# A change to a kernel

A Trainium2 kernel in raw Bass. Each change is traced through the code before it is run; then its result is given, and at the end why.

## The inputs

From the reference program:

~~~python
D_MODEL = 1024
BATCH = 1
SEQ = 512
DEPTH = 2
GRID_W = 64
CTX_LEN = 256
HEAD_DIM = 64
GQA_Q_HEADS = 8
GQA_KV_HEADS = 2
GQA_GROUP = GQA_Q_HEADS // GQA_KV_HEADS
DIFF_HEADS = 4
DIFF_V_DIM = 2 * HEAD_DIM
CONV_CH = 512
CONV_WIDTH = 31
D_FF = -(-8 * D_MODEL // (3 * 256)) * 256
Q_BLOCK = 128
ROPE_THETA = 10000.0
EPS = 1e-6
ATTN_SCALE = HEAD_DIM ** -0.5
GQA_Q_W = GQA_Q_HEADS * HEAD_DIM
GQA_KV_W = GQA_KV_HEADS * HEAD_DIM
DIFF_QK_W = DIFF_HEADS * 2 * HEAD_DIM
DIFF_V_W = DIFF_HEADS * DIFF_V_DIM
CONV_IN_W = 2 * CONV_CH
IN_WIDTHS = (GQA_Q_W, GQA_KV_W, GQA_KV_W, DIFF_QK_W, DIFF_QK_W, DIFF_V_W, CONV_IN_W)
D_IN = sum(IN_WIDTHS)
IN_OFFSETS = tuple(int(v) for v in np.cumsum(IN_WIDTHS)[:-1])
N_BRANCH = 3
kernel_name = "hybrid_gqa_diffattn_conformer_prefix_dit"
~~~

The reference program's inputs, by name, type and shape:

~~~text
x: float32 [1, 512, 1024]
c: float32 [1, 1024]
ctx: float32 [1, 256, 1024]
c_ctx: float32 [1024]
w_mod: float32 [2, 1024, 6144]
b_mod: float32 [2, 6144]
g_norm1: float32 [2, 1024]
w_in: float32 [2, 1024, 3328]
w_gate: float32 [2, 1024, 3072]
b_gate: float32 [2, 3072]
g_q_gqa: float32 [2, 64]
g_k_gqa: float32 [2, 64]
g_q_diff: float32 [2, 64]
g_k_diff: float32 [2, 64]
lambda_q1: float32 [2, 64]
lambda_k1: float32 [2, 64]
lambda_q2: float32 [2, 64]
lambda_k2: float32 [2, 64]
g_subln: float32 [2, 128]
w_dw: float32 [2, 31, 512]
b_dw: float32 [2, 512]
g_conv_ln: float32 [2, 512]
b_conv_ln: float32 [2, 512]
w_a: float32 [2, 512, 1024]
w_b: float32 [2, 512, 1024]
w_c: float32 [2, 512, 1024]
w_out: float32 [2, 1024, 1024]
g_norm2: float32 [2, 1024]
w_ffn_in: float32 [2, 1024, 5632]
w_ffn_out: float32 [2, 2816, 1024]
~~~

## The kernel

This version passes the check below. Parts that the changes do not touch are left out, as marked.

~~~python
from contextlib import ExitStack, contextmanager
import math
import numpy as np
import concourse.bass as bass
from concourse import mybir
F32 = mybir.dt.float32
F32R = mybir.dt.float32r
ALU = mybir.AluOpType
ACT = mybir.ActivationFunctionType
AX_X = mybir.AxisListType.X
P = 128
D = 1024
# ... lines 13 to 15 left out
TOK = LAT + CTX
# ... lines 17 to 21 left out
CC = CONV_CH // P
# ... lines 23 to 28 left out
FILL = {
    (0, "gate"): [8, 4, 4, 8, 4, 4, 8, 4, 4, 8, 4, 4],
    (1, "gate"): [4, 4, 4, 4, 4, 4, 4, 4],
# ... lines 32 to 37 left out
SECOND = [[1, 3, 3, 1, 1, 3, 3, 1, 2, 3, 3, 2], [1, 1, 3, 1, 1, 3, 2, 0]]
IN_TILES = 26
GROUPS = [[(0, 4), (4, 4), (8, 4), (12, 4), (16, 4), (20, 2)], [(0, 8), (8, 8), (16, 6)]]
SLOTS, STAGES = 3, 2
KEEP_BUSY = [(0, 0), (2, 5), (6, 5), (2, 4)]
OPS = ("A11", "S3", "A12", "S1", "S2", "A22", "S4")
OPERANDS = ("B11", "T3", "B21", "T1", "T2", "T4", "B22")
ROLES = "acadbcd"
VECTOR_LOWS = (0, 1, 3)
def plain(l, g):
    return 0 if l == 0 and g else GROUPS[l][g][1]
EARLY = 4
AHEAD = [(1, 2, 3), (1, 2, 3, 4)]
LIGHT = [(0, 2), (0, 0), (0, 2), (5, 0)]
HEAD_TAPS = [{7: [(0, 0), (0, 0), (0, 0), (0, 3), (0, 3), (0, 6)]},
             {4: LIGHT, 5: LIGHT, 6: LIGHT, 7: [(0, 3), (0, 3), (0, 2), (0, 4)]}]
MERGE_TAPS = [[1] * 4 + [9] * 12, [1] * 4 + [7] * 9 + [6] * 3]
MOD_GROUP = 256
MOD_GROUPS = 6 * D // MOD_GROUP
MOD_FIRST = 2 * D // MOD_GROUP
SH1, SC1, GT1, SH2, SC2, GT2 = range(6)
# ... lines 59 to 68 stand in the diff
SOON_SLOTS = [3, 4]
V_C = 0
V_BMOD = V_C + KC * 2
V_G = V_BMOD + DEPTH * 6 * KC * 2
V_BGATE = V_G + DEPTH * 2 * KC * 2
V_GQK = V_BGATE + DEPTH * 24
V_GSUB = V_GQK + DEPTH * 4
V_BDW = V_GSUB + DEPTH
V_GLN = V_BDW + DEPTH * CC
V_BLN = V_GLN + DEPTH * CC
V_LAM = V_BLN + DEPTH * CC
VECS = V_LAM + DEPTH * 4 * HEAD
K_COS, K_SIN, K_ONES, K_BLOCK, K_ID = 0, LAT, 2 * LAT, 2 * LAT + P, 2 * LAT + 2 * P
CONSTS = 2 * LAT + 3 * P
class Counts:
    def __init__(self, banks):
        self.n, self.loops, self.banks = {}, [], banks
    def at(self, name, off=0):
        v = self.n.get(name, 0) + off
        for i, per in self.loops:
            if per.get(name):
                v = i * per[name] + v
        return v
    def pair(self, name, off=0):
        return self.banks[name][self.n.get(name, 0) + off]
    def step(self, name, k=1):
        self.n[name] = self.n.get(name, 0) + k
# ... lines 96 to 103 left out
def merge_order(l):
    half = lambda q, here=True: [("mod", q, None)] if l == 0 and here else []
    order = [("gate", 0, j) for j in range(EARLY)]
    for b in range(2):
        for j in range(KC):
            here = b == 0 and j >= EARLY
            order += half(0, here) + ([("gate", b, j)] if b or j >= EARLY else [])
            order += half(1, here) + [("branch", b, j)]
    order += [("gate", 2, j) for j in AHEAD[l]] + [("gate", 2, 0)]
    for j in range(KC):
        order += ([("gate", 2, j)] if j and j not in AHEAD[l] else []) + [("branch", 2, j)]
    return order
def weight_tiles(upto=None):
    w = []
    for l in range(DEPTH):
        w += [KC * P] * 26
        if l == upto:
# ... lines 121 to 123 left out
        for g, (_, n) in enumerate(GROUPS[l]):
            w += [KC * P] * (2 * plain(l, g)) + [0] * (7 * (n - plain(l, g)) // 2) + [n * P] * KC
# ... lines 126 to 128 left out
def feature_pairs():
    out = []
    for l in range(DEPTH):
        at = len(weight_tiles(l)) + len(merge_order(l)) + KC
        for g, (k0, n) in enumerate(GROUPS[l]):
            at += 2 * plain(l, g)
            out += [(l, g, k0 + plain(l, g) + i, 2 * at + 7 * i) for i in range(n - plain(l, g))]
            at += 7 * (n - plain(l, g)) // 2 + KC
    return out
def merge_tiles(l, b, j):
    order = merge_order(l)
    last = order.index(("branch", b, j))
    first = max([i + 1 for i in range(last) if order[i][0] == "branch"], default=EARLY)
    start = len(weight_tiles(l))
    return start + first, start + last
def near_tiles(l):
    return merge_tiles(l, 0, 0)[1] + SLOTS, merge_tiles(l, 1, KC - 1)[1] + 1
# ... lines 146 to 149 left out
def build(nc, xT, vecs, consts, wdw, w_mod, w_in, w_gate, w_br, w_out, w_fi, w_fo, out):
    x_next = nc.dram_tensor("x_next", (P, KC, LAT), F32).ap()
    with ExitStack() as ctx:
# ... lines 153 to 155 left out
        def S(name):
            if name not in sems:
                sems[name] = ctx.enter_context(nc.semaphore("s_" + name))
            return sems[name]
        with nc.sbuf_tensor("UNDERF", [P, 4 * KC * TOK - 2 * MOD_FIRST * KC * P], F32), \
                nc.sbuf_tensor("FIRST", [P, 2 * MOD_FIRST, KC * P], F32) as FIRST:
            pass
        with nc.sbuf_tensor("UNDER", [P, 2 * KC * TOK], F32), nc.sbuf_tensor("SOONB", [P, 2 * KC * TOK], F32) as SOONB:
            pass
        H = sb("H", [P, 2, KC, TOK], F32R)
        RB = sb("RB", [P, 2 * KC * TOK], F32R)
        WHI = sb("WHI", [P, SLOTS, KC * P], F32R)
        WLO = sb("WLO", [P, SLOTS, KC * P], F32R)
        STG = sb("STG", [P, STAGES, KC * P], F32)
        with nc.sbuf_tensor("UNDERX", [P, 4 * TOK], F32), nc.sbuf_tensor("XP", [P, 2 * 6 * 256], F32R) as XP:
            pass
        X = sb("X", [P, KC, TOK], F32)
        M = sb("M", [P, KC * TOK], F32)
        with nc.sbuf_tensor("UT", [P, CC * UW], F32R) as UT:
            pass
        U = sb("U", [P, CC * UW], F32)
        G = sb("G", [P, TOK], F32)
# ... lines 178 to 184 left out
        SCX = sb("SCX", [P, 4 * KC + P - 4], F32R)
# ... lines 186 to 195 left out
        QB = RB[:, 0:4 * TOK].rearrange("p (b s t) -> p b s t", b=2, s=2)
        KB = RB[:, 4 * TOK:8 * TOK].rearrange("p (b s t) -> p b s t", b=2, s=2)
        VB = RB[:, 8 * TOK:12 * TOK].rearrange("p (b s k d) -> p b s k d", b=2, s=2, k=6)
        PT = RB[:, 12 * TOK:16 * TOK].rearrange("p (s k q) -> p s k q", s=2, k=6)
        PTS = [[PT[:, s] for s in range(2)],
# ... lines 201 to 203 left out
        VGM = RB[:, 8 * TOK:10 * TOK].rearrange("p (k m c) -> p k m c", k=6, m=2)
# ... lines 205 to 209 left out
        MM = M[:, 0:KC * TOK].rearrange("p (k t) -> p k t", k=KC)
# ... lines 211 to 216 left out
        SCW = v4(K, K_COS, KC, 32)
# ... lines 218 to 234 left out
        aux = [ps("aux0", 512), ps("aux1", 512)]
# ... lines 236 to 238 left out
        def ranges(l, wide):
            if l == 0:
                return [(0, 384), (384, 384)]
            return [(0, LAT), (LAT, CTX)] if wide else [(0, LAT)]
# ... lines 243 to 254 left out
        kind_of = lambda j: "gqa" if j < 4 else "diff" if j < HEADS else "gate"
# ... lines 256 to 259 left out
        def next_tiles(l, j):
            wide, slim = ranges(l, True), ranges(l, False)
            if j == HEADS:
                return [(f"m{i}", slim) for i in range(EARLY)]
            return ([("q", slim), ("a", slim)] if j < 4 else
                    [("k", wide), ("q", slim), ("v", wide), ("g", slim)])
        def slot_steps(l, j):
            return SECOND[l] if j == 1 else FILL[l, kind_of(j)]
        def slot_ends(l, j):
            fill, done, out, total = slot_steps(l, j), 0, [], OPENING[l] if j == 1 else 0
            ends = [(name, r, r == len(rngs) - 1) for name, rngs in next_tiles(l, j) for r in range(len(rngs))]
# ... lines 271 to 297 left out
        def raw_steps():
            out = []
            for g in range(len(GROUPS[0])):
                out += [("up", (g, f), RAW_UP[f]) for f in range(plain(0, g))]
                out += [("pair", (g, i), n) for i, n in enumerate(RAW_PAIR[g])]
                out += [("down", (g, j), RAW_DOWN[g][j]) for j in range(KC)]
# ... lines 304 to 323 left out
        def down_banks(g, j):
            kind = "acc" if j % 2 else "aux"
            return [(kind, *banks[kind][at[("down", g, j), i]], at[("down", g, j), i]) for i in range(nr(0))]
# ... lines 327 to 352 left out
        at = {}
        half_end = []
# ... lines 355 to 359 left out
        first_pair = [min([p for p, q in enumerate(pair_list) if q[0] == l], default=None) for l in range(DEPTH)]
        def pairs_of(l, g):
            return [p for p, q in enumerate(pair_list) if q[:2] == (l, g)]
# ... lines 363 to 367 left out
        def half_slot(t, x):
            return t[:, x // 2 % SLOTS, x % 2 * 512:x % 2 * 512 + 512]
        def turn_of(p):
            return 1 - (p - pairs_of(*pair_list[p][0:2])[0]) % 2
# ... lines 372 to 381 left out
        BANK = {"a": sco[0][:, 0:512], "b": sco[0][:, 512:1024], "c": sco[1][:, 0:512], "d": sco[1][:, 512:1024]}
        HALF = TOK // 2
        BR4 = RB[:, 0:8 * TOK].rearrange("p (s k t) -> p s k t", s=2, k=4)
# ... lines 385 to 406 left out
        def _(sp):
            c = Counts(banks)
            def tile(src, n):
                t = c.at("tile")
                i = load_no[t]
                s = i % STAGES
                for h, (a, w) in enumerate(halves(n)):
                    if i >= STAGES:
                        before = loads[i - STAGES]
                        sp.wait_ge(S("w_split"), made(before, h))
                        if h == 0 and tile_width[before] < tile_width[t]:
                            sp.wait_ge(S("w_split"), made(before, 1))
                    sp.dma_start(STG[:, s, a:a + w], src[:, a:a + w]).then_inc(S(f"w_load{s}_{h}"), 16)
                c.step("tile")
# ... lines 421 to 447 left out
            def pair_load(p):
                l, g, f, _ = pair_list[p]
                before = [v for v in range(p) if turn_of(v) == turn_of(p)]
                for n in range(4):
                    if n == 0 and before:
                        lows_made(before[-1])
                    if turn_of(p) == 0 and p == pairs_of(l, g)[1]:
                        t = next(v for v in reversed(loads) if v < c.at("tile") and load_no[v] % STAGES == n // 2)
                        sp.wait_ge(S("w_split"), made(t, 1))
                    elif n == 0 and turn_of(p) and not before:
# ... lines 458 to 460 left out
            def raws_for(*step, upto=RAWS):
                if step[0] == 0:
                    for i in list(raws(*step))[c.at("raw") - raws(*step).start:upto]:
                        raw(i)
                        c.step("raw")
# ... lines 466 to 479 left out
            for l in range(DEPTH):
# ... lines 481 to 492 left out
                for kind, b, j in merge_order(l):
# ... lines 494 to 496 left out
                    elif kind == "gate":
# ... lines 498 to 515 left out
                    else:
                        sp.dma_start(X[:, ks, 0:LAT], x_next[:, ks, :]).then_inc(S(f"x_back{j}"), 16)
                for g, (k0, n) in enumerate(GROUPS[l]):
                    for f in range(plain(l, g)):
                        for s in range(2):
                            tile(w_fi[l, f * 2 + (2 * k0 + s)], KC * P)
                            if l == 0 and (f, s) == (2, 1):
                                raws_for(l, "up", g, 1, upto=2)
                            elif l == 0 and (f, s) == (3, 0):
                                raws_for(l, "up", g, 1)
                            elif l == 0 and (f, s) == (3, 1):
                                raws_for(l, "up", g, 2, upto=1)
                    pairs, after = pairs_of(l, g), pairs_of(l, g + 1)
                    for i, p in enumerate(pairs[2:]):
                        pair_load(p)
                        raws_for(l, "pair", g, 1 + i)
                    c.step("tile", 7 * len(pairs) // 2)
                    for j in range(KC):
                        if j < STAGES and pairs:
                            lows_made(pairs[-1])
                        if j == 3 and after:
# ... lines 537 to 543 stand in the diff
                            raws_for(l, "down", g, j - 2)
                    if l == 0:
                        raws_for(l, "down", g, KC - 2)
                        raws_for(l, "down", g, KC - 1)
                    if after:
                        pair_load(after[1])
                        raws_for(l, "pair", g + 1, 0)
                        if len(after) == 2:
                            raws_for(l, "pair", g + 1, 1)
                if l == 0:
                    low, value = low_ready(len(pair_list) - 1, OPS.index("S2"))
                    sp.wait_ge(S(low), value)
                    sp.wait_ge(S("s_add"), 4 * len(pair_list))
                    sp.dma_start(K[:, 0:K_ONES], consts[:, 0:K_ONES]).then_inc(S("angles"), 16)
            for j in range(KC):
                sp.wait_ge(S("x_out"), j + 1)
                sp.dma_start(out[:, j, :], X[:, j, 0:LAT]).then_inc(S("stored"), 16)
            sp.wait_ge(S("stored"), 16 * KC)
        @block.gpsimd
        def _(pool):
            c = Counts(banks)
            def split(n):
                t = c.at("tile")
                s, g = t % SLOTS, load_no[t] % STAGES
                for h, (a, w) in enumerate(halves(n)):
                    pool.wait_ge(S("w_hi"), 2 * t + h + 1)
                    nc.gpsimd.tensor_tensor(WLO[:, s, a:a + w], STG[:, g, a:a + w], WHI[:, s, a:a + w].bitcast(F32),
                                            ALU.subtract).then_inc(S("w_split"), 1)
                c.step("tile")
            def pair_split(p):
                for i, name in enumerate(OPS):
                    if i in VECTOR_LOWS:
                        continue
                    x = pair_list[p][3] + i
                    pool.wait_ge(S("w_hi"), x + 1)
                    nc.gpsimd.tensor_tensor(half_slot(WLO, x), pair_store(p, RAW_PLACE[name]), half_slot(WHI, x).bitcast(F32),
# ... lines 580 to 587 left out
            def attention(l):
                items = attention_items(l)
                for _ in range(len(weight_tiles(l)) - 26 + 4 + SLOTS - c.at("tile")):
# ... lines 591 to 609 left out
            for l in range(DEPTH):
                for t in range(4 + SLOTS if l == 0 else 4):
# ... lines 612 to 620 left out
                for kind, _, _ in merge_order(l)[c.at("tile") - len(weight_tiles(l)):]:
                    if lo <= c.at("tile") < hi:
                        c.step("tile")
                        continue
# ... lines 625 to 630 left out
                for g, (k0, n) in enumerate(GROUPS[l]):
                    for f in range(plain(l, g)):
                        for s in range(2):
                            split(KC * P)
                    for p in pairs_of(l, g):
                        pair_split(p)
                    c.step("tile", 7 * len(pairs_of(l, g)) // 2)
# ... lines 638 to 640 left out
        def _(pe):
# ... lines 642 to 652 left out
            def close_acc(mm, b):
                mm.then_inc(S("acc_full"), 1)
# ... lines 655 to 657 left out
            def open_aux(more=0):
                b = c.at("aux", more) % 2
                n = opened["aux"][b]
                opened["aux"][b] = n + 1
                pe.wait_ge(S(f"aux_free{b}"), n + 1)
                return aux[b]
            def close_aux(mm):
                mm.then_inc(S("aux_full"), 1)
                b = c.at("aux") % 2
                banks["aux"].append((b, opened["aux"][b] - 1))
                c.step("aux")
# ... lines 669 to 672 left out
            def product(dst, lh, ll, rh, rl, first, last, again=False):
                nc.tensor.matmul(dst, lh, rh, start=first, stop=False, skip_group_check=again)
                nc.tensor.matmul(dst, lh, rl, start=False, stop=False, skip_group_check=again)
                return nc.tensor.matmul(dst, ll, rh, start=False, stop=last, skip_group_check=again)
            def wait_half(h):
                pe.wait_ge(S("w_split"), made(c.at("tile"), h))
            def feature_pair(p):
                l, g, f, x = pair_list[p]
                w = HALF
                for i in range(7):
                    if i == 0 and p:
                        pe.wait_ge(S("mix_read"), mix_read(p - 1, "g"))
                    elif i == 1 and p:
                        pe.wait_ge(S("mix_made"), mix_made(p - 1, "c21"))
                    elif i == 2:
                        pe.wait_ge(S("mix_read"), mix_read(p, "y"))
                    elif i == 3 and p:
                        pe.wait_ge(S("mix_made"), mix_made(p - 1, "c12"))
                    elif i == 4 and p:
                        pe.wait_ge(S("mix_made"), mix_made(p - 1, "u"))
                    elif i == 5:
                        pe.wait_ge(S("mix_read"), mix_read(p, "z"))
                    elif i == 6:
                        pe.wait_ge(S("mix_made"), mix_made(p, "v"))
                    name = OPERANDS[i]
                    if p == pairs_of(l, g)[0] and i in (0, 1, 3, 4):
                        pe.wait_ge(S("col_sum"), sum(v < (g, 0) for v in TURN_DOWN))
# ... lines 700 to 703 left out
                    hi_, lo_ = half_slot(WHI, x + i), half_slot(WLO, x + i)
                    first = i in (0, 1, 3, 4)
                    for k in range(4):
                        mm = product(BANK[ROLES[i]][:, 0:w], hi_[:, k * P:(k + 1) * P], lo_[:, k * P:(k + 1) * P],
                                     operand(name, 0)[:, k, :], operand(name, 1)[:, k, :], first and k == 0, k == 3, not first)
                    mm.then_inc(S("mix_full"), 1)
                    half_end.append(("mix_full", 7 * p + i + 1))
            def tile(kn, moving, rngs, ready=None, again=None, between=None, name=None, where=None, gate=False):
                s = c.at("tile") % SLOTS
                where = where or (len(rngs) - 1, kn // 2)
                for n, (a, w) in enumerate(rngs):
                    dst = open_aux() if gate else open_acc()
                    for k in range(kn):
                        if n == 0 and k in (0, kn // 2):
                            wait_half(k // (kn // 2))
                        if ready and n == 0:
                            pe.wait_ge(S(ready[0]), ready[1] + k + 1)
                        if again and n == 1:
                            pe.wait_ge(S(again[0]), again[1] + k + 1)
                        if between and (n, k) == where:
                            between()
                        mm = product(dst[:, 0:w], WHI[:, s, k * P:(k + 1) * P], WLO[:, s, k * P:(k + 1) * P],
                                     moving(0, k)[:, a:a + w], moving(1, k)[:, a:a + w], k == 0, k == kn - 1)
                    at[name, n] = c.at("aux" if gate else "acc")
                    if gate:
                        close_aux(mm)
# ... lines 730 to 735 stand in the diff
                dsts = [open_acc() for _ in rngs]
                odsts = [open_aux(n) for n in range(len(others))]
                keep_busy(dsts[0], busy)
                for step in range(KC + lag):
                    for run, group in ahead.get(step, ()):
                        run(group)
                    for n, k in enumerate((step, step - lag)):
                        if not 0 <= k < KC:
                            continue
                        if k in (0, KC // 2):
                            pe.wait_ge(S("w_split"), made(t + n, k // (KC // 2)))
                        if n == 0:
                            pe.wait_ge(S(sem), ready + k + 1)
                        s = (t + n) % SLOTS
                        for i, (dst, (a, w)) in enumerate(zip(odsts, others) if n else zip(dsts, rngs)):
                            mm = product(dst[:, 0:w], WHI[:, s, k * P:(k + 1) * P], WLO[:, s, k * P:(k + 1) * P],
                                         H[:, 0, k, a:a + w], H[:, 1, k, a:a + w], k == 0, k == KC - 1)
                            if k == KC - 1 and n == 0:
                                at[name, i] = c.at("acc")
                                close_acc(mm, acc.index(dst))
                            elif k == KC - 1:
                                at[other, i] = c.at("aux")
                                close_aux(mm)
                half_end.extend([("acc_full", c.at("acc") + 1)] * 2)
                half_end.extend([("aux_full", c.at("aux"))] * 2)
# ... lines 761 to 765 left out
            def gate_tile(l, b, j, between=None, where=None):
                tile(KC, normed, ranges(l, False), between=between, where=where, name=(l, b, j, "gate"), gate=True)
            def branch_tile(l, b, j, between=None):
                tile(CC, lambda s, k: PAIR[:, HOME[4 * (b % 2) + k], s, :], ranges(l, False), name=(l, b, j, "br"),
                     ready=("bsplit", 8 * l + 4 * b) if b < 2 else ("c_split", CC * l), between=between)
# ... lines 771 to 773 left out
            def turn_pending():
                while c.at("turn") < c.at("mod"):
# ... lines 776 to 783 left out
            def tile_chunks(name, rngs):
                s = c.at("tile") % SLOTS
                for n, (a, w) in enumerate(rngs):
                    dst = open_acc()
                    for k in range(KC):
                        if n == 0 and k in (0, KC // 2):
                            wait_half(k // (KC // 2))
                        mm = product(dst[:, 0:w], WHI[:, s, k * P:(k + 1) * P], WLO[:, s, k * P:(k + 1) * P],
                                     H[:, 0, k, a:a + w], H[:, 1, k, a:a + w], k == 0, k == KC - 1)
                        if k == KC - 1:
                            at[name, n] = c.at("acc")
                            close_acc(mm, acc.index(dst))
                            if n == len(rngs) - 1:
                                half_end.extend([("acc_full", c.at("acc") + 1)] * 2)
                                c.step("tile")
                        yield
            def mod_half(q):
# ... lines 801 to 803 left out
                s = c.at("tile") % SLOTS
                row = 512 * (g % 2)
                for k in range(4):
                    if k % 2 == 0:
                        wait_half(k // 2)
                    for w in (WHI, WLO):
                        mm = nc.tensor.matmul(sco[0][:, row:row + MOD_GROUP], SCX[:, 4 * (4 * q + k):4 * (4 * q + k) + P],
                                              w[:, s, k * MOD_GROUP:(k + 1) * MOD_GROUP],
                                              start=(q == k == 0 and w is WHI), stop=(q == 1 and k == 3 and w is WLO))
                mm.then_inc(S("mod_full"), 1)
                mod_halves.step("mod")
                half_end.extend([("mod_full", mod_halves.at("mod") + 1)] * 2)
                c.step("tile")
                c.step("mod", q)
            def turn_mod():
                g = c.at("turn")
                c.step("turn")
# ... lines 821 to 826 left out
            def turn_soon(n):
                pe.wait_ge(S("soon_w"), 2 * KC * (n + 1))
                if n == 0:
                    pe.wait_ge(S("mod_sum"), 1 + c.at("turn"))
# ... lines 831 to 836 left out
            def turn_cols(n, behind=None):
                pe.wait_ge(S("gv"), 2 * KC * (n + 1))
                if n:
                    pe.wait_ge(S("col_sum"), n)
                if behind is not None:
                    pe.wait_ge(S("mix_made"), mix_made(behind, "c12"))
                    pe.wait_ge(S("mix_read"), mix_read(behind, "g"))
                for s in range(STREAMS[n]):
                    for k in range(KC):
                        t = nc.tensor.transpose(sco[s][:, k * P:(k + 1) * P], GV[n][s][:, k * P:(k + 1) * P], IDENT)
                t.then_inc(S("col_full"), 1)
            def head_sums(p, n, name, uses, kind="acc"):
                pe.wait_ge(S("xsw"), squared(name[0], name[2], name[1], n))
                for i, (a, w) in enumerate(sum_parts(n)):
                    at[name, i] = c.at("aux")
                    close_aux(nc.tensor.matmul(open_aux()[:, 0:w], BLOCK, XS[:, p, a:a + w], start=True, stop=True))
            def turn_v(name, uses):
                wait_free("acc", *uses)
                for i in range(2):
                    dst = open_aux()
# ... lines 857 to 859 left out
                    close_aux(t)
            def scores(l, g, j, q, k0):
# ... lines 862 to 865 left out
                for a, w, o in ([(0, LAT, 0), (LAT, CTX, LAT)] if k0 == 0 else [(LAT, CTX, 0)]):
                    for n, (x, y) in enumerate(((0, 0), (0, 1), (1, 0))):
                        for m in range(2):
                            h = slice(m * HEAD, m * HEAD + HEAD)
                            mm = nc.tensor.matmul(sco[m][:, o:o + w], QB[h, j % 2, x, q:q + P], KB[h, kv, y, a:a + w],
                                                  start=n == 0, stop=n == 2)
                            if n == 2 and (k0 or a):
                                mm.then_inc(S(f"scored{m}"), 1)
                c.step("sc")
            def turn_probs(name, slot, k0, ready):
                c.step(ready)
                pe.wait_ge(S(ready), c.at(ready))
                ks = list(range(k0, 6))
                for i, part in enumerate([ks[0:3], ks[3:6]] if k0 == 0 else [ks]):
                    dst = open_aux()
# ... lines 881 to 883 left out
                    close_aux(t)
            def weigh(name, j, g, k0, turned):
# ... lines 886 to 888 left out
                for k in range(k0, 6):
                    mm = product(dst[:, 0:256], VB[:, kv, 0, k, :], VB[:, kv, 1, k, :],
                                 PTS[0][0][:, k, :], PTS[0][1][:, k, :], k == k0, k == 5)
                at[name] = c.at("acc")
                close_acc(mm, acc.index(dst))
            def weigh_map(l, g, k0, m):
                wait_free("aux", *(at[(l, e, m), p] for e in (g - 1, g) for p in range(2 if k0 == 0 else 1)))
                dst = open_acc()
                for k in range(k0, 6):
                    for s in range(2):
                        mm = nc.tensor.matmul(dst[:, 0:256], VGM[:, k, m, :], PTS[m][s][:, k, :],
                                              start=(k == k0 and s == 0), stop=(k == 5 and s == 1))
                at[l, g, "o", m] = c.at("acc")
                close_acc(mm, acc.index(dst))
            def sub_sums(name, use):
                wait_free("acc", use)
                at[name] = c.at("aux")
                close_aux(nc.tensor.matmul(open_aux()[:, 0:256], ONES, OSQ, start=True, stop=True))
            def attention(l):
# ... lines 908 to 910 left out
                def project(j):
                    for t, rngs in next_tiles(l, j):
                        yield from tile_chunks((l, j, t), rngs)
# ... lines 914 to 960 left out
            def norm(l, k, n):
# ... lines 962 to 968 left out
                dsts = [open_aux(i) for i in range(2)]
                keep_busy(dsts[1], KEEP_BUSY[2 * l + k][0])
                pe.wait_ge(S("nadd"), c.at("nadd"))
                for dst, (a, w, _) in zip(dsts, norm_parts(n)):
                    nc.tensor.matmul(dst[:, 0:w], ONES, MM[:, 0, a:a + w], start=True, stop=False)
                pe.wait_ge(S("nsq"), c.at("nsq"))
                for i, (dst, (a, w, _)) in enumerate(zip(dsts, norm_parts(n))):
                    at["sums", l, k, i] = c.at("aux")
                    close_aux(nc.tensor.matmul(dst[:, 0:w], ONES, MM[:, KC - 1, a:a + w], start=False, stop=True))
            def first_rows(n):
# ... lines 979 to 981 left out
                for k in range(KC):
                    q = slice(32 * (k % 4), 32 * (k % 4) + 32)
                    mm = nc.tensor.matmul(sco[0][q, 512 * (n % 2):512 * (n % 2) + MOD_GROUP], SCW[:, k, :],
                                          FIRST[:, 2 * n + k // 4, k % 4 * MOD_GROUP:(k % 4 + 1) * MOD_GROUP],
                                          start=k < 4, stop=k >= 4)
                mm.then_inc(S("f_full"), 1)
            def first_turn(n):
# ... lines 989 to 991 left out
                for k in range(2):
                    mm = nc.tensor.matmul(sco[1][:, 512 * (n % 2) + 2 * k:512 * (n % 2) + 2 * k + 2],
                                          FROW[n % 2][:, k * P:(k + 1) * P], SEL, start=True, stop=True)
                mm.then_inc(S("f_turned"), 1)
# ... lines 996 to 1012 left out
            for l in range(DEPTH):
                if l:
                    norm(l, 0, TOK)
                wide, slim = ranges(l, True), ranges(l, False)
                n = n_tok(l)
                uses = lambda t, rngs: [at[(l, 0, t), r] for r in range(len(rngs))]
                if paired(l, 0):
                    tile_pair(wide, slim, 2 * KC * l, (l, 0, "k"), (l, 0, "q"),
# ... lines 1021 to 1023 left out
                    tile(KC, normed, wide, name=(l, 0, "v"), where=(0, KC // 2),
                         between=lambda: head_sums(1, TOK, (l, 0, "ks"), uses("k", wide)))
                    head_sums(0, n, (l, 0, "qs"), uses("q", slim), "aux")
                else:
                    tile(KC, normed, wide, ready=("h_ready", 2 * KC * l), name=(l, 0, "k"))
                    tile(KC, normed, slim, name=(l, 0, "q"), between=lambda: head_sums(1, TOK, (l, 0, "ks"), uses("k", wide)))
                    tile(KC, normed, wide, name=(l, 0, "v"), between=lambda: head_sums(0, n, (l, 0, "qs"), uses("q", slim)))
                tile(KC, normed, slim, name=(l, 0, "a"), between=lambda: turn_v((l, 0, "vt"), uses("v", wide)))
                attention(l)
                half = lambda q, here=True: mod_half(q) if l == 0 and here else None
                for b in range(2):
                    for j in range(KC):
# ... lines 1036 to 1040 left out
                        at["turned", l, b, j] = c.at("turn")
                        branch_tile(l, b, j)
                if l == 0:
                    turn_pending()
                    at["turned", l, "mean"] = at["turned", l, "root"] = c.at("turn")
# ... lines 1046 to 1050 left out
                else:
                    at["turned", l, "mean"] = at["turned", l, "root"] = c.at("turn")
# ... lines 1053 to 1055 left out
                    gate_tile(l, 2, 3, between=lambda: conv_sums(l, 1), where=(0, 6))
                    gate_tile(l, 2, 4)
                gate_tile(l, 2, 0, between=turn_pending)
                for j in range(KC):
                    if j and j not in AHEAD[l]:
                        gate_tile(l, 2, j, between=turn_pending)
                    at["turned", l, 2, j] = c.at("turn")
                    branch_tile(l, 2, j, turn_pending)
                turn_pending()
                at["merged", l] = dict(c.n)
                tile_pair(slim, slim, KC * l, (l, "out", 0), (l, "out", 1), "msplit", 3)
                for j in range(2, KC):
                    if l == 0 and j in (3, 7):
                        turn_soon(j // 4)
                    tile(KC, normed, slim)
                norm(l, 1, n)
                for g, (k0, m) in enumerate(GROUPS[l]):
                    for f in range(plain(l, g)):
                        if (g, f) == (0, 0):
                            tile_pair(slim, slim, 2 * KC * l + KC, (l, "up", 0), (l, "up", 1),
                                      busy=KEEP_BUSY[2 * l + 1][1])
                            continue
                        for s in range(2):
                            if l:
                                tile(KC, normed, slim)
                            else:
                                tile(KC, normed, slim, name=(l, "up", 2 * f + s), gate=s == 1)
                    for p in pairs_of(l, g):
# ... lines 1084 to 1096 stand in the diff
        def _(act):
            c = Counts(banks)
            split = Counts(banks)
            def wait_acc():
                b, n = c.pair("acc")
                act.wait_ge(S("acc_full"), c.at("acc") + 2)
                c.step("acc")
                return b
            def wait_aux():
                b, n = c.pair("aux")
                act.wait_ge(S("aux_full"), c.at("aux") + 1)
                c.step("aux")
                return b
            def settle():
                act.sem_inc(S("act_turn"), 1)
            def hi():
                if split.at("half") < 2 * len(tile_width):
                    hi_half()
                    hi_half()
            def hi_half():
                x = split.at("half")
                t, h = divmod(x, 2)
                if x >= 2 * SLOTS:
                    name, value = half_end[x - 2 * SLOTS]
                    if h == 0 or (name, value) != half_end[x - 2 * SLOTS - 1]:
                        act.wait_ge(S(name), value)
                if tile_width[t]:
                    s, i = t % SLOTS, load_no[t]
                    a, w = halves(tile_width[t])[h]
                    act.wait_ge(S(f"w_load{i % STAGES}_{h}"), i // STAGES * 16 + 16)
                    nc.scalar.activation(WHI[:, s, a:a + w], STG[:, i % STAGES, a:a + w], ACT.Copy).then_inc(S("w_hi"), 1)
                else:
# ... lines 1129 to 1134 left out
                    nc.scalar.activation(half_slot(WHI, x), pair_store(p, RAW_PLACE[name]), ACT.Copy).then_inc(S("w_hi"), 1)
# ... lines 1136 to 1140 left out
            def mid_half_hi(p, j):
# ... lines 1142 to 1144 left out
                fn(BR4[:, 0, f - GROUPS[l][g][0], w * j:w * j + w], mix("AB"[j]), ACT.Copy, sem="mix_high")
# ... lines 1146 to 1149 left out
            def feature_pairs_out(ps):
                for p in ps:
                    l, _, _, x = pair_list[p]
                    w = HALF
                    for i in range(7):
# ... lines 1155 to 1161 left out
                        elif i == 1:
# ... lines 1163 to 1167 left out
                        elif i == 2:
# ... lines 1169 to 1186 left out
            def take_aux(use):
                act.wait_ge(S("aux_full"), use + 1)
# ... lines 1189 to 1265 left out
            def attention(l):
# ... lines 1267 to 1274 left out
                def slot(j, s, later=False):
                    if j == HEADS:
                        rngs = dict(next_tiles(l, j))
                        for t, r, done in slot_ends(l, j)[s]:
                            a, w = rngs[t][r]
# ... lines 1280 to 1293 left out
                    rngs = dict(next_tiles(l, j))
                    for t, r, done in ends[s]:
                        a, w = rngs[t][r]
# ... lines 1297 to 1299 left out
                        elif t == "k":
# ... lines 1301 to 1303 left out
                        elif t == "v":
                            evac_copy(XS[:, 1, a:a + w], u, w)
                        elif t == "a":
# ... lines 1307 to 1323 left out
                for g, (j, i, q, k0) in enumerate(items):
# ... lines 1325 to 1348 left out
                    elif i % 2:
# ... lines 1350 to 1390 left out
            def gate(l, b, j):
                for r, (a, w) in enumerate(ranges(l, False)):
# ... lines 1393 to 1395 left out
                    bank = take_aux(at[(l, b, j, "gate"), r])
# ... lines 1397 to 1400 left out
            def gate_ahead(l, j, r):
                a, w = ranges(l, False)[r]
                evac_gate(l, 2, j, at[(l, 2, j, "gate"), r], ahead_store(l, j, a, w), a, w)
# ... lines 1404 to 1506 left out
            for l in range(DEPTH):
                wide, slim = ranges(l, True), ranges(l, False)
# ... lines 1509 to 1515 left out
                for r, (a, w) in enumerate(slim):
# ... lines 1517 to 1526 left out
                for r, (a, w) in enumerate(slim):
# ... lines 1528 to 1532 left out
                for b in range(2):
                    for j in range(KC):
# ... lines 1535 to 1537 left out
                        if b or j >= EARLY:
                            hi()
                            gate(l, b, j)
# ... lines 1541 to 1553 left out
                slim = ranges(l, False)
                if l == 0:
                    hi()
                    for r in range(len(slim)):
# ... lines 1558 to 1562 left out
                    for r in range(len(slim)):
# ... lines 1564 to 1589 left out
                bank, before = banks["aux"][at[(l, 2, AHEAD[l][-1], "gate"), nr(l) - 1]]
                act.wait_ge(S(f"aux_free{bank}"), before + 2)
                fn(ahead_all(l), ahead_all(l), ACT.Sigmoid, sem="presig2")
                gate(l, 2, 0)
                for j in range(KC):
                    if j and j not in AHEAD[l]:
                        hi()
                        gate(l, 2, j)
# ... lines 1598 to 1606 left out
                for j in range(KC):
# ... lines 1608 to 1610 left out
                    elif j:
# ... lines 1612 to 1615 left out
                for g, (k0, m) in enumerate(GROUPS[l]):
                    for f in range(plain(l, g)):
                        hi()
                        for i, (a, w) in enumerate(slim):
# ... lines 1620 to 1624 left out
                        for i, (a, w) in enumerate(slim):
                            if l == 0 or (g, f) == (0, 0):
                                bb, m_ = banks["aux"][at[(l, "up", 2 * f + 1), i]]
# ... lines 1628 to 1632 left out
                            fn((BR if l else BR4)[:, 0, f, a:a + w], T[:, a:a + w], ACT.Copy, sem="midh")
                        if (l, g, f) == (0, 0, 0):
                            block_hi("T1", "T3", "T2")
                        if (l, g, f) == (0, 0, plain(0, 0) - 1):
                            block_hi("T4")
                    feature_pairs_out(pairs_of(l, g))
# ... lines 1639 to 1641 left out
                    for j in range(KC):
                        hi()
                        if squares and j == 1:
                            act.wait_ge(S("gv"), 2 * RAWS)
# ... lines 1646 to 1652 left out
        def _(dve):
# ... lines 1654 to 1778 left out
            def attention(l):
# ... lines 1780 to 1803 left out
                for g, (j, i, q, k0) in enumerate(items):
# ... lines 1805 to 1814 left out
                    elif after:
# ... lines 1816 to 1965 left out
            def residual(l, j, rngs, part, paired=False, down=None):
                for i, (a, w) in enumerate(rngs):
                    if down is not None and j % 2 == 0:
                        _, b, _, u = down_banks(down, j)[i]
                        dve.wait_ge(S("aux_full"), u + 1)
                    elif paired:
                        u = at[(l, "out", 1), i]
                        dve.wait_ge(S("aux_full"), u + 1)
# ... lines 1974 to 1976 left out
                    kind, src = ("aux", aux[b]) if paired or down is not None and j % 2 == 0 else ("acc", acc[b])
# ... lines 1978 to 1982 left out
            def weight_sum(p, name):
# ... lines 1984 to 1991 left out
                elif name in ("S1", "S2") and p:
                    low, value = low_ready(p - 1, OPS.index(name))
                    dve.wait_ge(S(low), value)
                elif name == "S1":
# ... lines 1996 to 2000 left out
            def weight_low(p, i):
                x = pair_list[p][3] + i
                dve.wait_ge(S("w_hi"), x + 1)
                tt(half_slot(WLO, x), pair_store(p, RAW_PLACE[OPS[i]]), half_slot(WHI, x).bitcast(F32), ALU.subtract).then_inc(S("s_low"), 1)
# ... lines 2005 to 2015 left out
            def mid_half_lo(p, j):
# ... lines 2017 to 2020 left out
                tt(BR4[:, 1, k, w * j:w * j + w], mix("AB"[j]), BR4[:, 0, k, w * j:w * j + w].bitcast(F32),
                   ALU.subtract).then_inc(S("mid_chunks" if j else "mid_half"), 1)
                c.step("mid_chunks" if j else "mid_half")
# ... lines 2024 to 2078 left out
            for name in ("madd", "mod_sum", "mid_chunks", "mid_half"):
# ... lines 2080 to 2110 left out
            for l in range(DEPTH):
                wide, slim = ranges(l, True), ranges(l, False)
# ... lines 2113 to 2123 left out
                rope(0, [at[(l, 0, "q"), r] for r in range(len(slim))], "aux" if paired(l, 0) else "acc")
# ... lines 2125 to 2128 left out
                def merge(b, j):
                    for r, (a, w) in enumerate(slim):
                        u = at[(l, b, j, "br"), r]
                        bank, before = banks["acc"][u]
                        gate = G[:, a:a + w]
                        if b == 0 and j < EARLY:
                            gate = MM[:, 4 + j, a:a + w]
                            dve.wait_ge(S("presig"), EARLY * l + j + 1)
                        elif b == 2 and j in AHEAD[l]:
                            gate = ahead_store(l, j, a, w)
                            dve.wait_ge(S("presig2"), l + 1)
                        else:
                            gb, gn = banks["aux"][at[(l, b, j, "gate"), r]]
                            dve.wait_ge(S(f"aux_free{gb}"), gn + 2)
                        dve.wait_ge(S("acc_full"), u + 2)
                        if b == 0:
                            tt(MM[:, j, a:a + w], gate, acc[bank][:, 0:w], ALU.mult).then_inc(S(f"acc_free{bank}"), 1)
                        else:
                            dve.wait_ge(S("madd"), c.at("madd") + 1)
                            tt(T[:, a:a + w], gate, acc[bank][:, 0:w], ALU.mult).then_inc(S(f"acc_free{bank}"), 1)
# ... lines 2149 to 2151 left out
                def mod_groups(upto):
                    while c.at("mod") < upto:
# ... lines 2154 to 2158 left out
                def weights_lo(upto):
                    while near[0] < min(upto, near[1]):
                        t = near[0]
                        s, g = t % SLOTS, load_no[t] % STAGES
                        for h, (a, w) in enumerate(halves(tile_width[t])):
                            dve.wait_ge(S("w_hi"), 2 * t + h + 1)
                            tt(WLO[:, s, a:a + w], STG[:, g, a:a + w], WHI[:, s, a:a + w].bitcast(F32), ALU.subtract).then_inc(S("w_split"), 1)
# ... lines 2166 to 2168 left out
                for b in range(2):
                    for j in range(KC):
                        start, end = merge_tiles(l, b, j)
                        mod_groups(at["turned", l, b, j])
                        if end - start == 3:
                            weights_lo(start + SLOTS + 1)
                        conv_taps(l, MERGE_TAPS[l][KC * b + j])
                        weights_lo(end + SLOTS)
# ... lines 2177 to 2179 left out
                        weights_lo(end + SLOTS + 1)
# ... lines 2181 to 2228 left out
                    merge(2, j)
                    for i in {4: (0, 1, 2), 5: (3, 4, 5), 6: (6, 7)}.get(j, ()) if l == 0 else ():
                        weigh_soon(i)
                mod_groups(at["merged", l]["turn"])
                for k in range(4 if l else 1, KC):
                    merged_lo(k)
                c.n.update((k, at["merged", l][k]) for k in ("acc", "aux"))
                for j in range(KC):
                    dve.wait_ge(S(f"x_back{j // 2}"), 16 * (l + 1))
                    residual(l, j, slim, GT1, paired=j == 1)
                    if j:
                        add_square(j - 1, n)
                    if l == 0 and j in (3, 7):
                        soon_sum(j // 4)
                    for i in {1: (8, 9), 2: (10, 11), 3: (12,), 4: (13, 14), 5: (15,)}.get(j, ()) if l == 0 else ():
                        weigh_soon(i)
                all_evacuated()
                norm(l, 1, n)
                if l == 0:
                    block_sums(l, "T1", "T3")
# ... lines 2249 to 2257 stand in the diff
                                b_ = banks["aux"][u][0]
                                dve.wait_ge(S("aux_full"), u + 1)
                                dve.wait_ge(S(name), c.at(name) + 1)
                                tt(T[:, a:a + w], G[:, a:a + w], aux[b_][:, 0:w], ALU.mult).then_inc(S(f"aux_free{b_}"), 1)
                            else:
                                wait_read(dve, c, "acc", nr(l))
# ... lines 2264 to 2269 stand in the diff
                            ins = tt(mid[:, 1, f, a:a + w], T[:, a:a + w], mid[:, 0, f, a:a + w].bitcast(F32), ALU.subtract)
                            ins.then_inc(S(name), 1)
                            c.step(name)
                        if (l, g, f) == (0, 0, 0):
                            block_sums(l, "T2", "T4")
                            block_lows("T1", "T3", "T2")
                        for i in raws(l, "up", g, f) if l == 0 else ():
                            weigh_raw(i)
                        if (l, g, f) == (0, 0, plain(0, 0) - 1):
                            block_lows("T4")
                    feature_pairs_out(pairs_of(l, g))
                    if l == g == 0:
                        col_sum(0)
                    if g == 0:
                        dve.wait_ge(S("col_sum"), 7 if l else 1)
                    for j in range(KC):
                        if l == 0 and TURN_DOWN.get((g, j)):
                            col_sum(TURN_DOWN[g, j])
                        residual(l, j, slim, GT2, down=None if l else g)
                        for i in raws(l, "down", g, j) if l == 0 else ():
                            weigh_raw(i)
                        ahead = pairs_of(l, g + 1)[0:1] if j >= 5 else []
                        for p in ahead:
# ... lines 2293 to 2295 left out
                            elif j == 6:
# ... lines 2297 to 2303 left out
                        if l == DEPTH - 1 and g == len(GROUPS[l]) - 1:
                            for back in range(1, len(slim) + 1):
# ... lines 2306 to 2371 left out
~~~

## The check

Each version is built for the chip and then run in the instruction-level simulator with its race detector on. The run must end, and the outputs must be finite and agree with the reference within bounds. A version can fail by a data race, a semaphore race, a deadlock, NaN or inf, wrong values, a read of memory that it has not written, or a refusal by the build. The simulator fills memory that was never written with NaN and refuses most reads of bytes that still belong to an earlier tile. The race detector takes semaphore waits and drains, with what follows from them, as order. Queue order serves between TensorE's matmuls and transposes, except in the row-tile case below; on another engine it does not order a compute instruction's write after an earlier compute instruction's read, whatever the distance. It also counts as data races, when nothing orders them, two engines on one PSUM bank and 32-partition quadrant, reads included; two matmuls from different row tiles of one tiling mode into one bank and quadrant; and two Pool instructions in which different Q7 cores both read or both write the same 16 partitions, the cores being counted from each operand's start partition. A wait on an engine's compute instruction covers its earlier compute instructions. Most reads of SBUF or PSUM bytes last written under another tensor's name are refused, padding included.

## Change 1, to the kernel above

~~~diff
--- before.py
+++ after.py
@@ -59,10 +59,10 @@
 LATER = [(0, GT2), (1, SH1), (1, SC1), (1, GT1), (1, SH2), (1, SC2), (1, GT2)]
 STREAMS = [2, 2, 2, 1, 1, 1, 1]
 RAWS = len(LATER) * KC
-RAW_UP = [0, 3, 5, 0]
+RAW_UP = [0, 3, 4, 1]
 RAW_PAIR = [[], [1, 1, 1, 1], [1, 1, 1, 1], [2, 2, 2, 1], [2, 1, 2, 1], [1, 0]]
 RAW_DOWN = [[0, 1, 1, 1, 1, 0, 0, 0], [0, 0, 1, 1, 1, 1, 0, 0], [0, 0, 1, 1, 1, 1, 1, 0], [1] * 7 + [0], [1] * 6 + [0, 0], [0] * 8]
-TURN_DOWN = {(0, 0): 0, (1, 2): 1, (2, 2): 2, (3, 0): 3, (3, 6): 4, (4, 0): 5, (5, 0): 6}
+TURN_DOWN = {(0, 1): 0, (1, 2): 1, (2, 2): 2, (3, 0): 3, (3, 6): 4, (4, 0): 5, (5, 0): 6}
 TURNED_BEFORE = [0, 1, 2, 3, 3, 4, 5]
 RAW_SLOTS = 2
 SOON = [SH2, SC2]
@@ -537,7 +537,7 @@
                             pair_load(after[0])
                         tile(w_fo[l, j][:, k0 * P:(k0 + n) * P], n * P)
                         if (l, g) == (0, 0) and j < 3:
-                            raws_for(l, "up", g, 2, upto=3 + j)
+                            raws_for(*((l, "up", g, 2, 3 + j) if j < 2 else (l, "up", g, 3, RAWS))[:4], upto=3 + j)
                         if l == 0 and j == 1 and len(pairs) == 4:
                             raws_for(l, "pair", g, 3)
                         if l == 0 and j >= 2:
@@ -730,6 +730,24 @@
                     else:
                         close_acc(mm, acc.index(dst))
                 half_end.extend([("aux_full", c.at("aux")) if gate else ("acc_full", c.at("acc") + 1)] * 2)
+                c.step("tile")
+            def first_down(m, k0, name, between=None):
+                s = c.at("tile") % SLOTS
+                rngs = ranges(0, False)
+                dsts = [open_aux(n) for n in range(2)]
+                for k in range(m):
+                    if k in (0, m // 2):
+                        wait_half(k // (m // 2))
+                    if between and k == m - 1:
+                        between()
+                    for n, (dst, (a, w)) in enumerate(zip(dsts, rngs)):
+                        pe.wait_ge(S(("mid_half", "mid_chunks")[n]), 1 + k0 + k + 1)
+                        mm = product(dst[:, 0:w], WHI[:, s, k * P:(k + 1) * P], WLO[:, s, k * P:(k + 1) * P],
+                                     BR4[:, 0, k, a:a + w], BR4[:, 1, k, a:a + w], k == 0, k == m - 1)
+                        if k == m - 1:
+                            at[name, n] = c.at("aux")
+                            close_aux(mm)
+                half_end.extend([("aux_full", c.at("aux"))] * 2)
                 c.step("tile")
             def tile_pair(rngs, others, ready, name, other, sem="h_ready", lag=0, ahead={}, busy=0):
                 t = c.at("tile")
@@ -1084,13 +1102,17 @@
                         feature_pair(p)
                     c.step("tile", 7 * len(pairs_of(l, g)) // 2)
                     for j in range(KC):
+                        turn = None
                         if l == 0 and (g, j) in TURN_DOWN:
                             if g == 0:
                                 pe.wait_ge(S("soon_sum"), len(SOON))
-                            turn_cols(TURN_DOWN[g, j], max(pairs_of(l, g), default=None))
-                        if l == 0:
-                            tile(m, lambda s, k: BR4[:, s, k, :], slim, ready=("mid_half", 1 + k0) if j == 0 else None,
-                                 again=("mid_chunks", 1 + k0) if j == 0 else None, name=("down", g, j), gate=j % 2 == 0)
+                            turn = lambda: turn_cols(TURN_DOWN[g, j], max(pairs_of(l, g), default=None))
+                        if l == j == 0:
+                            first_down(m, k0, ("down", g, j), turn)
+                        elif l == 0:
+                            if turn:
+                                turn()
+                            tile(m, lambda s, k: BR4[:, s, k, :], slim, name=("down", g, j), gate=j % 2 == 0)
                         else:
                             tile(m, mid, slim, ready=("mid_chunks", 1 + FC * l + k0) if j == 0 else None)
         @block.scalar
@@ -2249,9 +2271,12 @@
                 for g, (k0, m) in enumerate(GROUPS[l]):
                     for f in range(plain(l, g)):
                         c.step("acc", nr(l))
-                        for i, (a, w) in enumerate(slim):
-                            name = "mid_chunks" if i == len(slim) - 1 else "mid_half"
-                            if l == 0 or (g, f) == (0, 0):
+                        last_plain = l == 0 and f == plain(0, 0) - 1
+                        for i, (a, w) in [*enumerate(slim), *([(2, slim[0]), (3, slim[1])] if last_plain else ())]:
+                            name = "mid_chunks" if l or i % 2 else "mid_half"
+                            if i >= 2:
+                                pass
+                            elif l == 0 or (g, f) == (0, 0):
                                 b_, before = banks["acc"][at[(l, "up", 2 * f), i]]
                                 dve.wait_ge(S(f"acc_free{b_}"), before + 2)
                                 u = at[(l, "up", 2 * f + 1), i]
@@ -2264,6 +2289,8 @@
                                 b_ = wait_acc()
                                 dve.wait_ge(S(name), c.at(name) + 1)
                                 tt(T[:, a:a + w], G[:, a:a + w], acc[b_][:, 0:w], ALU.mult).then_inc(S(f"acc_free{b_}"), 1)
+                            if last_plain and i < 2:
+                                continue
                             c.step("midh")
                             dve.wait_ge(S("midh"), c.at("midh"))
                             mid = BR if l else BR4
~~~

### Trace

**1. The hunks, in order.**
- Constants: `RAW_UP` becomes `[0, 3, 4, 1]`, so one raw moves from f=2 to f=3. `TURN_DOWN` key (0,0) becomes (0,1), same value 0.
- SP down loop, (l,g)=(0,0): at j=2 the raw load names step f=3 instead of f=2.
- PE: new `first_down`, which opens both aux banks, iterates k outside ranges, waits on `mid_half`/`mid_chunks`, calls `between` at k=m-1 and appends to `half_end`.
- PE down loop: j=0 of each layer-0 group uses `first_down`. `turn_cols` is passed in there and called ahead of `tile` for other j.
- DVE up loop: for the last plain f, both T products come first, then both low-half subtracts (i=2, 3).

**2. SP raw order.** f=1 owns raws 0 to 2, f=2 owns 3 to 6, f=3 owns 7. Tiles (2,1), (3,0) and (3,1) issue 0,1, then 2, then 3. Down j=0 takes slice `[1:3]` = raws 4,5, and j=1 takes `[3:4]` = raw 6. At j=2 the `[:4]` cut leaves `(l, "up", g, 3)`, whose start is 7, so `[0:5]` of a one-element list gives raw 7. The issue sequence is the same as before, and the total stays 8, so later raw numbers do not shift.

**3. Can DVE hang on raw 7 at f=3?** Raw 7 follows the load of down tile 10, which reuses the stage of tile 8 and so needs tile 8 split. Previously DVE waited for raw 7 at f=2, before any f=3 product. The passing code therefore shows that tile 8's high half is made without DVE's f=3 work. Now DVE waits after both f=3 subtracts, which is a weaker demand on the same chain. Raws 4 to 6 still arrive at f=2 after loads of tiles 8 and 9. No cycle appears.

**4. DVE last plain f, run by hand.** At f=3, i=0 waits `mid_half` ≥ 4 (one initial, three from f=0..2), writes T[0:384], increments the aux free semaphore and continues. i=1 does the same with `mid_chunks` ≥ 4 on T[384:768]. i=2 steps `midh`, waits, and subtracts into `mid[:, 1, f, 0:384]` with `mid_half`. i=3 does the other half with `mid_chunks`. Each semaphore gets exactly one increment, reaching 5.

Does i=1 need something ACT makes only after the i=0 subtract? Its waits are `acc_free` from the G evacuation, which ACT does in its first loop, then `aux_full` and an older `mid_chunks`. None depends on `midh`. ACT copies range 0 while DVE writes range 1, and these bytes are disjoint.

**5. Are the subtract's reads ordered?** T is written by DVE itself, and VectorE program order alone is not enough: the Trainium skill's VectorE page warns that a same-engine read after write needs a semaphore. ACT's copy loop looks up `banks["aux"][at[(l, "up", 2 * f + 1), i]]` for the product's release, and its copy reads T; DVE then waits `midh`. The exact ACT wait between these lines is left out, but ACT must wait for T in the passing code too, and the product's `.then_inc(S(f"aux_free{b_}"), 1)` still signals it. The high half read by the subtract is covered by that same `midh` count. The final `mid_chunks` increment remains the last DVE instruction of the f, so a later wait on it covers the i=2 read of T as well.

**6. Layer 1 of that loop.** `last_plain` is false and slim has one range, so i=0 and `name = "mid_chunks" if l` gives the old name. Layer 0 with f<3 gives `mid_half` for i=0 and `mid_chunks` for i=1, as before.

**7. `first_down` counts.** For g=0, m=4, k0=0: k=0 waits 2 on both semaphores and k=3 waits 5, which match step 4. For g=3, k0=12: waits 14 to 17. For g=5, m=2, k0=20: waits 22 and 23, with `wait_half` at k=0 and k=1. `mid_half_lo` writes halves of `HALF` = 384 columns, matching `ranges(0, False)`, with `mid_chunks` for j=1. So each range waits on the semaphore of its own columns.

**8. Interleaved groups in PSUM.** Do two open accumulations clear each other's bits? `first_mm` clears the whole 2 KiB bank over the written quadrants, by the Trainium skill's PSUM page. `aux0` and `aux1` are separate 512-column fp32 tensors, one bank each, so the groups are independent. The transposes in `between` write `sco`, other banks again. The matmuls and transposes here use a full 128-row contraction, so no two row tiles meet.

**9. Aux bookkeeping.** `open_aux(0)` and `open_aux(1)` take banks c%2 and (c+1)%2, each opened once. `close_aux` then records `opened - 1` for each in the same order. `at[name, n]` is set before each close, so `down_banks` finds both uses. `half_end` gets the count after both closes, so ACT overwrites WHI only once both ranges are done. Opening both early needs frees only from earlier DVE products or the previous group's residual j=6; DVE performs those without this tile.

**10. `turn_cols(0)` moved to j=1.** DVE runs `col_sum(0)` before its j loop, so it now waits until PE finishes down j=0. Does PE's j=0 need DVE past that point? It needs mids (5 each), both aux banks freed by f=3 products, and weight tile 8. Step 3 shows tile 8's high half is made without DVE's f=3 work. `turn_cols(0)` needs `gv` ≥ 16, met by raw 7, which DVE weighs at f=3 before `col_sum(0)`. `behind` is None since group 0 has no pairs, and `soon_sum` is still waited. The later `feature_pair` count of keys below (1,0) still gives 1. This closes without a cycle.

**11. Turns inside `first_down`, g=3,4,5.** Raws finished before the down loops total 36, 49 and 56, against needs of 32, 48 and 56. The last raw needed belongs to an early pair of the group, which DVE reaches without the down product. `col_sum` ≥ 3, 5, 6 come from (2,2), (3,6), (4,0), all earlier. The waits on `mix_made(behind, "c12")` and `mix_read(behind, "g")` moved with the call, so `sco` is guarded as before. DVE's own `col_sum` at j=0 comes after all pair mids, so PE's k=m-1 wait can be met.

**12. Weighing.** No fault was met. The riskiest new access is the interleaved pair of accumulations with the turn inside. It closes through `dsts = [open_aux(n) for n in range(2)]` on separate banks and the per-range wait `1 + k0 + k + 1`. The next riskiest is the later `col_sum(0)`, closed in step 10. The forecast is that the version passes; the remaining risk lies in left-out lines using the moved raw or turn.

Verdict before the run: it passes the check (chance of passing: 88 in 100).

### Result

The version passed the check.

## Why change 1 passed

A near version deadlocked:

~~~text
DeadlockException: Deadlock detected!
simulate(): machine quiescent with 51 timeline(s) still parked — deadlock:
  core 0 I-1964: parked on SemWait { wait: SyncWait { sync_type: semaphore, id: 155, ant_name: Some("s_w_hi"), wait_mode: sem_ge_imm, wait_value: Some(203), wait_reg: None }, receive_overhead_ns: 35 }
  core 0 I-19860: parked on SemWait { wait: SyncWait { sync_type: semaphore, id: 109, ant_name: Some("s_w_load1_0"), wait_mode: sem_ge_imm, wait_value: Some(816), wait_reg: None }, receive_overhead_ns: 8 }
[cut]
~~~

From that version to this one:

~~~diff
--- before.py
+++ after.py
@@ -538,5 +538,5 @@
                         tile(w_fo[l, j][:, k0 * P:(k0 + n) * P], n * P)
                         if (l, g) == (0, 0) and j < 3:
-                            raws_for(l, "up", g, 2, upto=3 + j)
+                            raws_for(*((l, "up", g, 2, 3 + j) if j < 2 else (l, "up", g, 3, RAWS))[:4], upto=3 + j)
                         if l == 0 and j == 1 and len(pairs) == 4:
                             raws_for(l, "pair", g, 3)
~~~

The place most easily broken is the handover of raw 7. With `RAW_UP = [0, 3, 4, 1]`, step f=2 owns raws 3 to 6 and f=3 owns raw 7. SP has issued 0 to 3 before the down tiles; j=0 adds 4 and 5, and j=1 adds 6. At j=2 the new call names f=3, whose start is 7, so the slice `[0:5]` yields raw 7.

The near version kept `raws_for(l, "up", g, 2, upto=3 + j)`. At j=2 its slice is `[4:5]` of four raws, which is empty, and raw 7 is skipped. The call for down step 1 comes after tile 101; had SP reached it, its slice would start at 7 - 8, `[-1:...]`, so raw 8 would be taken next and 7 never.

DVE's `weigh_raw` for f=3 then has no load to consume, and `turn_cols(0)` needs `gv` 16. The message fits: `s_w_load1_0` 816 is the load of tile 101, down j=3, and `s_w_hi` 203 is its first half. ACT waits for tile 98 before that load, so `first_down` had finished. SP likely stopped in `pair_load(after[0])` just before tile 101; its wait is left out.

The deciding rule is from the code: SP must load each raw that DVE's per-step list consumes.

The trace in hindsight. The forecast was right. Step 2 decided it: it ran the slices and found raw 7 issued at j=2, exactly what the near version loses. Step 11 is false in "The last raw needed belongs to an early pair": for g=4 the 48th raw, index 47, falls in the third of four pairs (43–44, 45, 46–47, 48). Its totals 36, 49 and 56 recount correctly. Step 5 is false in "the last DVE instruction of the f": at f=3 `weigh_raw(7)` and `block_lows("T4")` still follow the `mid_chunks` increment, though a wait on that increment covers the i=2 read all the same. Step 5 also rests on a left-out ACT wait and on the passing code. The pass settles the doubts about the later `col_sum(0)` and the interleaved aux groups in the simulator only; the chip was not run.

To carry over. When a change moves an item from one step's list to another's, recount the slices of every producer call that names the old step, and check that the consumer's items are all issued, including the one that changed owner.
